# A change to a kernel

A Trainium2 kernel in raw Bass. Each change is traced through the code before it is run; then its result is given, and at the end why.

## The inputs

From the reference program:

~~~python
D_MODEL = 1024
BATCH = 1
SEQ = 256
DEPTH = 2
HEAD_DIM = 64
MIX_WIDTH = D_MODEL
MOBA_HEADS = 6
MLSTM_HEADS = 4
SWA_Q_HEADS = 6
SWA_KV_HEADS = 2
MOBA_WIDTH = MOBA_HEADS * HEAD_DIM
MLSTM_WIDTH = MLSTM_HEADS * HEAD_DIM
SWA_Q_WIDTH = SWA_Q_HEADS * HEAD_DIM
SWA_KV_WIDTH = SWA_KV_HEADS * HEAD_DIM
MOBA_BLOCK = 256
MOBA_TOPK = 3
MOBA_Q_CHUNK = 64
MLSTM_CHUNK = 64
CONV_WIDTH = 4
SWA_WINDOW = 128
ROPE_THETA = 10000.0
D_FF = 4 * D_MODEL
NORM_EPS = 1e-6
IN_SPLITS = (MOBA_WIDTH, MOBA_WIDTH, MOBA_WIDTH, SWA_Q_WIDTH, SWA_KV_WIDTH, SWA_KV_WIDTH, 2 * MLSTM_WIDTH, MLSTM_WIDTH, MLSTM_WIDTH, MLSTM_HEADS, MLSTM_HEADS)
IN_WIDTH = sum(IN_SPLITS)
GRID_W = 64
CTX_LEN = 256
N_Q_HEADS = 8
N_KV_HEADS = 2
GQA_GROUP = N_Q_HEADS // N_KV_HEADS
ATTN_WIDTH = N_Q_HEADS * HEAD_DIM
KV_WIDTH = N_KV_HEADS * HEAD_DIM
CONV_GROUPS = 4
CONV_WIDTH_2 = CONV_GROUPS * 64
CONV_K = 3
FOURIER_GROUPS = 4
FOURIER_GROUP_DIM = 64
N_BRANCHES = 3
D_FF_2 = 4 * D_MODEL
Q_BLOCK = 128
def setup_inputs(seed=0):
    out = dict(first_inputs(seed))
    for name, value in second_inputs(seed + 1).items():
        if name != "x":
            out[name + "_2"] = value
    return out
def setup_inputs(seed=0):
    import zlib
    import numpy as np
    out = dict(_drawn_inputs(seed))
    spreads = {}
    factors = {'conv_b': 4.109,
     'igate_b': 41.654,
     'mlstm_norm': 4.577,
     'moba_q_norm': 8.0,
     'moba_k_norm': 8.0,
     'swa_q_norm': 8.0,
     'swa_k_norm': 8.0,
     'swa_sinks': 3.645,
     'ctx_2': 8.0,
     'c_ctx_2': 3.045,
     'b_mod_2': 4.688,
     'g_norm1_2': 4.441,
     'g_norm2_2': 3.526,
     'g_q_2': 8.0,
     'g_k_2': 8.0}
    for name, (base, spread) in spreads.items():
        noise = np.random.default_rng([zlib.crc32(name.encode()), seed]).standard_normal(out[name].shape)
        drawn = base * np.exp(spread * noise) if base else spread * noise
        out[name] = __import__('jax').numpy.asarray(drawn.astype(out[name].dtype))
    for name, factor in factors.items():
        out[name] = (out[name] * factor).astype(out[name].dtype)
    return out
~~~

## The kernel

This version passes the check below. Parts that the changes do not touch are left out, as marked.

~~~python
from contextlib import ExitStack
import numpy as np
import concourse.bass as bass
from concourse import mybir
F32 = mybir.dt.float32
F32R = mybir.dt.float32r
ALU = mybir.AluOpType
ACT = mybir.ActivationFunctionType
AX_X = mybir.AxisListType.X
P = 128
D = 1024
KT = D // P
S = 256
NT = S // P
DEPTH = 2
DH = 64
FF = 4 * D
EPS = 1e-6
ISC = DH ** -0.5
# ... lines 20 to 32 left out
N_IN2 = B_G + 3 * D
QH, KVH = 8, 2
# ... lines 35 to 44 stand in the diff
N_F, N_Q, N_K, N_V = 0, 256, 768, 896
M_SH, M_SC, M_GT = (0, 24), (8, 32), (16, 40)
class Pass:
    def __init__(self, p):
# ... lines 49 to 55 stand in the diff
        self.src = 3 * DEPTH + 4 * p + mini
        self.norm = 2 * DEPTH + 2 * p + mini
        self.pow = 4 * DEPTH + 3 * p + 2 * mini
        self.mlp = DEPTH + p
# ... lines 60 to 104 left out
def build(nc, a, out):
    with ExitStack() as ctx:
        at = [16512]
        def sb(name, shape, dt=F32, where=None):
            size = 4 * int(np.prod(shape[1:]))
            offset = at[0] if where is None else where
            if where is None:
                at[0] += (size + 31) // 32 * 32
            return nc.alloc_sbuf_tensor_at(name, shape, dt, offset=offset)
        def sem(name):
            return ctx.enter_context(nc.semaphore(name))
        RAW = sb("RAW", [P, RAW_N, CW])
        HI = sb("HI", [P, HL_N, CW], F32R)
        LO = sb("LO", [P, HL_N, CW], F32R)
        X = sb("X", [P, NT, D])
        AH = sb("AH", [P, KT, S], F32R)
        AL = sb("AL", [P, KT, S], F32R)
        at_yn = at[0]
        YN = sb("YN", [P, NT, D])
        at_z = at[0]
# ... lines 125 to 132 left out
        PAR = sb("PAR", [P, 256])
        MOD = sb("MOD", [P, DEPTH, 48, 2])
        GN = sb("GN", [P, DEPTH, 4, DH])
        MN = sb("MN", [P, DEPTH, ML_H * DH])
        IFB = sb("IFB", [P, DEPTH, 2 * ML_H])
# ... lines 138 to 144 stand in the diff
        RS = sb("RS", [P, 64])
        NHALF = sb("NHALF", [P, 64])
# ... lines 147 to 177 left out
        DG = sb("DG", [P, NT, ML_H, P], F32, at_ptm)
        SG = sb("SG", [P, 4, S], F32, at_ptm)
# ... lines 180 to 186 stand in the diff
        A12 = sb("A12", [P, 2, 2, S], F32, at_yn)
        YA = sb("YA", [P, NT, 512], F32, at_yn + 4096)
        UB = sb("UB", [P, 3, 2, S], F32, at_pm)
        TM = sb("TM", [P, 2, 512], F32, at_pt)
# ... lines 191 to 193 left out
        CTX = sb("CTX", [P, NT, D])
# ... lines 195 to 198 left out
        GTB = sb("GTB", [P, D])
# ... lines 200 to 207 left out
        PS = ctx.enter_context(nc.psum_tensor("PS", [P, 8, 512], F32))
        s_cst = sem("constants_loaded")
        s_xin = sem("x_loaded")
        s_raw = [sem(f"raw_loaded_{i}") for i in range(RAW_N)]
        s_hi = sem("chunk_high_done")
        s_lo = sem("chunk_split_done")
# ... lines 214 to 222 stand in the diff
        s_cs = sem("silu_c")
        s_av = sem("act_chain")
# ... lines 225 to 228 left out
        s_src = sem("transpose_source")
        s_tp = sem("transposed")
        s_thi = sem("activation_high")
        s_tlo = sem("activation_low")
# ... lines 233 to 236 left out
        s_qtc = sem("qk_transposed_copied")
        s_s = sem("scores")
        s_sm = sem("scores_masked")
        s_nb = sem("row_max")
        s_e = sem("exp_done")
        s_pt = sem("probs_transposed")
        s_pe = sem("probs_copied")
        s_o = sem("head_output")
        s_oe = sem("head_output_copied")
# ... lines 246 to 275 left out
        s_scl = sem("norm_scales")
# ... lines 277 to 300 left out
        def tiled(w, l, r, kt, c, n):
            return w[l, r:r + kt * P, c:c + n].rearrange("(a p) n -> p a n", p=P)
        def mlp_chunks(up, down, l):
            for i in range(4):
# ... lines 305 to 307 left out
                for j in (2 * i, 2 * i + 1):
                    for h in range(2):
                        yield tiled(down, l, 512 * j, 4, 512 * h, 512), 4, 512
# ... lines 311 to 318 stand in the diff
            for c in (C_LQK, C_LQK + 256):
# ... lines 320 to 327 stand in the diff
        def chunks2(q):
# ... lines 329 to 334 stand in the diff
            yield tiled(w, l, 0, KT, B_K, 256), KT, 256
            for j in range(6):
                yield from halves(w, l, B_G + 512 * j)
            for name in ("w_conv_out_2", "w_four_out_2"):
# ... lines 339 to 349 stand in the diff
        @block.sync
        def _(sp):
            sp.dma_start(X[:, :, :], a["x"][0].rearrange("(t p) d -> p t d", p=P)).then_inc(s_xin, 16)
            def load(c, k, src, kt, n):
                sp.wait_ge(s_lo, c + 1)
# ... lines 355 to 375 stand in the diff
                    load(c, c, src, kt, n)
            sp.wait_ge(s_out, 16)
        @block.gpsimd
        def _(pool):
# ... lines 380 to 389 left out
            pool.wait_ge(s_src, 3 * DEPTH - 1)
# ... lines 391 to 399 left out
        def _(act):
            def cast(dst, src):
                return nc.scalar.copy(dst, src)
            chain = [0]
            def link(ins):
                chain[0] += 1
                ins.then_inc(s_av, 1)
                act.wait_ge(s_av, chain[0])
            n_cst = [0]
            def const(dst, src):
# ... lines 410 to 415 stand in the diff
            const(PR0[72:80, :], a["c_ctx_2"].rearrange("(k p) -> k p", p=P))
            const(PR0[80:112, :], a["conv_w"].rearrange("l j (k p) -> (l j k) p", p=P))
            const(PR0[112:120, :], a["conv_b"].rearrange("l (k p) -> (l k) p", p=P))
# ... lines 419 to 430 left out
            assert n_cst[0] == N_CONST
            act.wait_ge(s_par, 1)
            cast(PAR[:, 0:120], PS[:, 6, 0:120])
# ... lines 434 to 439 stand in the diff
                n = chunk_words(k)
                cast(HI[:, k % HL_N, 0:n], RAW[:, k % RAW_N, 0:n]).then_inc(s_hi, 1)
            def ahead(c):
                if c + SPLIT_LEAD < NCH:
                    split(c + SPLIT_LEAD, c + SPLIT_LEAD)
# ... lines 445 to 448 left out
            def high(n, scale=None, shift=None, steps=range(4)):
                for s in steps:
                    act.wait_ge(s_tp, n + s - steps[0] + 1)
                    dst = AH[:, 2 * s:2 * s + 2, :].rearrange("p a n -> p (a n)")
                    if scale is None:
                        cast(dst, PS[:, 6 + s % 2, :]).then_inc(s_thi, 1)
# ... lines 455 to 461 left out
                    cast(dst, TMP[:, s % 2, :]).then_inc(s_thi, 1)
            def copy_group(pair, c, dst, n):
                act.wait_ge(s_used, c + 1 + HL_N)
# ... lines 465 to 471 stand in the diff
                        if j < 4:
                            act.wait_ge(s_used, c + 8 * i + j + 1 + HL_N)
                            nc.scalar.activation(RL[:, j % 2, :], PS[:, 4 + (u + j) % 2, :], ACT.Relu).then_inc(s_rl, 1)
                            act.wait_ge(s_rl, 16 * q + 4 * i + j + 1)
                            nc.scalar.activation(HIDH[:, j // 2, 2 * (j % 2):2 * (j % 2) + 2, :].rearrange("p a n -> p (a n)"),
                                                 RL[:, j % 2, :], ACT.Square).then_inc(s_hh, 1)
# ... lines 478 to 490 stand in the diff
                        copy_group(k // 2 % 2, c0 + k, Z[:, :, 512 * (k // 2):512 * (k // 2) + 512], 512)
                    if k == 3:
                        act.wait_ge(s_gfree, g0 + 4)
                        nc.scalar.activation(QK[:, :, 0:12, :].rearrange("p t h d -> p t (h d)"),
                                             Z[:, :, 0:768], ACT.Square)
                    if k == 6:
                        copy_group(1, c0 + k, Z[:, :, 1536:1792], 256)
                        act.wait_ge(s_gfree, g0 + 6)
                        nc.scalar.activation(QK[:, :, 12:NQK, :].rearrange("p t h d -> p t (h d)"),
                                             Z[:, :, C_SQ:C_SV], ACT.Square).then_inc(s_sq, 1)
                    if k in (7, 8):
                        act.wait_ge(s_used, c0 + k + 1 + HL_N)
                        j = k - 7
                        cast(XP[:, 2 * j:2 * j + 2, 3:3 + S],
                             PS[:, 4 + j, :].rearrange("p (a n) -> p a n", a=2)).then_inc(s_ufree, 1)
                    if k == 10:
                        copy_group(0, c0 + k, Z[:, :, Z_LV:Z_GATE], 512)
                        act.wait_ge(s_gfree, g0 + 7)
# ... lines 509 to 526 left out
                def head_out(h):
                    act.wait_ge(s_o, h0 + h + 1 + 2)
                    col = DH * h if h < MOBA_H else DH * (h + ML_H)
                    cast(YN[:, :, col:col + DH],
                         PS[:, 4 + h % 2, 0:128].rearrange("p (t d) -> p t d", t=2)).then_inc(s_oe, 1)
# ... lines 532 to 548 left out
                for j in range(3):
                    last = cast(PTM[:, j, :, :].rearrange("p a n -> p (a n)"), PS[:, 3 + j, :])
                last.then_inc(s_mtc, 1)
                nc.scalar.activation(Z[:, :, Z_LO:Z_GATE], Z[:, :, Z_LO:Z_GATE], ACT.Sigmoid).then_inc(s_so, 1)
# ... lines 553 to 566 stand in the diff
            def keys_out(qk, j, ctx):
                act.wait_ge(s_qt2, j + 1)
                cast(KTB[:, :, S * ctx:S * ctx + S],
                     PS[:, 6, :].rearrange("p (a n) -> p a n", a=2)).then_inc(s_qc2, 1)
            def gate_rows(n):
                act.wait_ge(s_gt, n + 1)
# ... lines 573 to 579 stand in the diff
                    high(q.t - 4, *norm_scale(q, 0, 1))
                    ahead(c0 - 1)
                    copy_group(1, c0 - 1, ZN[:, :, N_K:1024], 256)
                    act.wait_ge(s_gfree, q.g + 2)
# ... lines 584 to 588 left out
                    cast(QK2[:, :, 11, :], QK2[:, :, 8, :]).then_inc(s_qw2, 1)
                    keys_out(q.qk - 1, 3 * (q.qk - 1), 1)
                else:
# ... lines 592 to 597 stand in the diff
                    if k < 3:
                        act.wait_ge(s_used, c0 + k + 1 + HL_N)
                        cast(UB[:, k, :, :].rearrange("p a n -> p (a n)"), PS[:, 4 + (q.u + k) % 2, :]).then_inc(s_ufree, 1)
# ... lines 601 to 604 left out
                    if k == 6:
                        copy_group(0, c0 + k, ZN[:, :, N_K:1024], 256)
                        act.wait_ge(s_gfree, g0 + 3 + 2)
# ... lines 608 to 614 left out
                    if k == 7:
                        act.wait_ge(s_fy, q.p + 1)
                        cast(YF[:, :, :].rearrange("p a n -> p (a n)"), PS[:, 6, :]).then_inc(s_fyc, 1)
                    if k >= 8 and k % 2 == 0:
                        j = k // 2 - 4
                        act.wait_ge(s_used, c0 + k + 1 + HL_N)
# ... lines 621 to 623 left out
                    if k == 9:
                        act.wait_ge(s_qk2, q.qk + 1)
                        cast(QK2[:, :, 10, :], QK2[:, :, 9, :])
                        cast(QK2[:, :, 11, :], QK2[:, :, 8, :]).then_inc(s_qw2, 1)
# ... lines 628 to 632 left out
                    for v in units(k):
# ... lines 634 to 640 left out
                        if v >= 4:
                            h, t = divmod(v - 4, 2)
                            act.wait_ge(s_o2, q.att + v - 4 + 1 + 2)
                            cast(YA[:, t, DH * h:DH * h + DH], PS[:, 2 + v % 2, 0:DH]).then_inc(s_oe2, 1)
                act.wait_ge(s_yc, q.p + 1)
                act.wait_ge(s_fyc, q.p + 1)
                act.wait_ge(s_used, c0 + 19 + HL_N)
                cast(AH[:, 0:2, :], YC[:, :, :])
                cast(AH[:, 2:4, :], YF[:, :, :]).then_inc(s_yh, 1)
                high(q.t + 4, steps=(2, 3))
                for k in range(19, 23):
# ... lines 652 to 664 stand in the diff
        @block.vector
        def _(dve):
            chain = [0]
            def link(ins):
                chain[0] += 1
# ... lines 670 to 684 stand in the diff
                tt(LO[:, k % HL_N, 0:n], RAW[:, k % RAW_N, 0:n], HI[:, k % HL_N, 0:n].bitcast(F32),
                   ALU.subtract).then_inc(s_lo, 1)
            def ahead(c):
                if c + SPLIT_LEAD < NCH:
                    split(c + SPLIT_LEAD, c + SPLIT_LEAD)
            def norm(n, m, src):
                dve.wait_ge(s_ss, n + 1)
                ts(MS[:, 0:2], SSQ[:, :], 1.0 / D, EPS, ALU.mult, ALU.add).then_inc(s_ms, 1)
# ... lines 693 to 695 left out
                last.then_inc(s_src, 1)
            def low(n, scaled, steps=range(4)):
                for s in steps:
                    dve.wait_ge(s_thi, n + s - steps[0] + 1)
                    full = TMP[:, s % 2, :] if scaled else PS[:, 6 + s % 2, :]
                    tt(AL[:, 2 * s:2 * s + 2, :].rearrange("p a n -> p (a n)"), full,
                       AH[:, 2 * s:2 * s + 2, :].rearrange("p a n -> p (a n)").bitcast(F32),
                       ALU.subtract).then_inc(s_tlo, 1)
            def add_group(c, half, res=X, gate=None, g=None):
                dve.wait_ge(s_used, c + 1 + HL_N)
                cols = slice(512 * half, 512 * half + 512)
                src = [PS[:, 2 * half + t, :] for t in range(NT)]
                if gate is not None:
                    dve.wait_ge(s_gfree, g + 2)
                    for t in range(NT):
                        last = tt(TM[:, t, :], src[t], gate[:, cols], ALU.mult)
                    link(last)
                    src = [TM[:, t, :] for t in range(NT)]
# ... lines 714 to 720 stand in the diff
                        if j < 4:
                            cols = 2 * (j % 2)
                            hid = HIDH[:, j // 2, cols:cols + 2, :].rearrange("p a n -> p (a n)")
                            dve.wait_ge(s_rl, 16 * q + 4 * i + j + 1)
                            stt(U2[:, j % 2, :], PS[:, 4 + (u + j) % 2, :], 0.0, RL[:, j % 2, :], ALU.max,
                                ALU.mult).then_inc(s_ufree, 1)
                            dve.wait_ge(s_ufree, u + 4 * i + j + 1 + 2)
# ... lines 728 to 741 stand in the diff
                    ahead(c0 + k)
                    if k == 7:
# ... lines 744 to 746 left out
                        ts(MS[:, 0:2 * NQK], MS[:, 0:2 * NQK], 1.0 / DH, EPS, ALU.mult, ALU.add).then_inc(s_ms, 1)
# ... lines 748 to 865 left out
                ts(MS[:, 0:8], MS[:, 0:8], 1.0 / DH, EPS, ALU.mult, ALU.add).then_inc(s_ms, 1)
                dve.wait_ge(s_rs, 4 * l + 3)
                link(tt(hm, hm, RS[:, 0:8].rearrange("p (t h) -> p t h", t=NT).unsqueeze(3)
                        .to_broadcast((P, NT, ML_H, DH)), ALU.mult))
# ... lines 870 to 897 stand in the diff
                w = NT * (10 - h1)
                link(nc.vector.tensor_reduce(MS[:, 0:w].rearrange("p (t h) -> p t h", t=NT), QK2[:, :, h1:10, :],
                                             AX_X, ALU.add))
                ts(MS[:, 0:w], MS[:, 0:w], 1.0 / DH, EPS, ALU.mult, ALU.add).then_inc(s_ms, 1)
            def head_norm(q, m, h1, signal):
# ... lines 903 to 912 left out
                last.then_inc(s_qk2, 1) if signal else link(last)
            def gate_diagonals(q, n, factor):
                gt = MOD[:, q.layer, M_GT[n]:M_GT[n] + 8, q.stream]
                last = stt(DGB[:, :, :], gt.unsqueeze(2).to_broadcast((P, 8, P)), factor,
# ... lines 917 to 924 stand in the diff
                    head_squares(q, q.qk - 1, 8)
# ... lines 926 to 931 stand in the diff
                        dve.wait_ge(s_ufree, q.u + 3 + 2)
                        link(tt(CXP[:, :, 1:1 + S], UB[:, 1, :, :], UB[:, 2, :, :], ALU.mult))
# ... lines 934 to 978 left out
                last.then_inc(s_src, 1)
                low(q.t + 4, False, (2, 3))
                for k in range(19, 23):
                    b, halfs = ((0, (0, 1)), (1, (0, 1)), (2, (0,)), (2, (1,)))[k - 19]
                    ahead(c0 + k)
                    for half in halfs:
                        if b < 2 and half == 0:
                            dve.wait_ge(s_bg, 2 * q.p + b + 1)
                        else:
                            dve.wait_ge(s_used, c0 + k + 1 + HL_N)
# ... lines 989 to 993 left out
                        last.then_inc(s_gfree, 1)
                        if b > 0:
                            dve.wait_ge(s_gfree, g0 + 9 + 2 * b + half + 1 + 2)
                            for t in range(NT):
                                last = tt(M2[:, t, cols], M2[:, t, cols], TM[:, t, :], ALU.add)
                            if b == 2 and half == 1:
                                last.then_inc(s_src, 1)
                            else:
                                link(last)
# ... lines 1003 to 1028 stand in the diff
                    pe.wait_ge(s_tlo, n + s + 1)
                    for k in range(2):
                        for t in range(NT):
# ... lines 1032 to 1038 stand in the diff
                hi = HI[:, k % HL_N, 0:kt * n].rearrange("p (a n) -> p a n", a=kt)
                lo = LO[:, k % HL_N, 0:kt * n].rearrange("p (a n) -> p a n", a=kt)
                return hi, lo
            def tokens_out(c, k, bank, kt, n, ah, al, first, last):
                arrived(c)
                hi, lo = slot(k, kt, n)
                for t in range(NT):
                    o = PS[:, bank + t, 0:n]
                    for j in range(kt):
                        th, tl = ah[:, j, 128 * t:128 * t + 128], al[:, j, 128 * t:128 * t + 128]
                        mm(o, th, hi[:, j, :], start=first and j == 0, stop=False)
                        mm(o, th, lo[:, j, :], start=False, stop=False)
                        ins = mm(o, tl, hi[:, j, :], start=False, stop=last and j == kt - 1)
                ins.then_inc(s_used, 1)
            def features_out(c, k, bank, ah, al):
                arrived(c)
                hi, lo = slot(k, KT, 256)
# ... lines 1056 to 1062 left out
                ins.then_inc(s_used, 1)
            def group(g, c, k, n=512):
                pe.wait_ge(s_gfree, g + 1)
                for h in range(2):
# ... lines 1067 to 1088 stand in the diff
                tokens_out(c0 + 6, 6, 2, KT, 256, AH, AL, True, True)
                for j in range(2):
                    pe.wait_ge(s_ufree, u0 + j + 1)
                    features_out(c0 + 7 + j, 7 + j, 4 + j, AH, AL)
                group(g0 + 4, c0 + 9, 9)
                pe.wait_ge(s_gfree, g0 + 6)
                tokens_out(c0 + LAST1, LAST1, 2, KT, 8, AH, AL, True, True)
                pe.wait_ge(s_qsw, l + 1)
                for j in range(6):
                    pe.wait_ge(s_qtc, 6 * l + j + 1)
                    for k in range(2 if j < 5 else 1):
                        for t in range(NT):
# ... lines 1101 to 1105 left out
                pe.wait_ge(s_qtc, 6 * l + 6 + 2)
                pe.wait_ge(s_gfree, g0 + 6 + 2)
                pe.wait_ge(s_ufree, u0 + 2 + 2)
                def scores(h):
# ... lines 1110 to 1116 left out
                    pe.wait_ge(s_sm, h0 + h + 1)
                    mm(PS[:, h % 2, 0:128], q[:, 0:128], k[:, 0:128], start=True, stop=True)
                    mm(PS[:, h % 2, 128:384], q[:, 128:256], k, start=True, stop=True).then_inc(s_s, 1)
                def turn(h):
                    pe.wait_ge(s_e, h0 + h + 1)
                    pe.wait_ge(s_pe, h0 + h + 1)
# ... lines 1123 to 1151 left out
                pe.wait_ge(s_oe, h0 + 12 + 2)
# ... lines 1153 to 1166 left out
                for h in range(ML_H):
                    o0, o1 = PS[:, 6, 65 * h:65 * h + 65], PS[:, 7, 65 * h:65 * h + 65]
                    mm(o0, PTM[:, 0, h, :], V65[:, 0, h, :], start=True, stop=True)
# ... lines 1170 to 1192 stand in the diff
                    for k in range(2):
                        for t in range(NT):
# ... lines 1195 to 1198 left out
            def gate_rows(n):
                pe.wait_ge(s_dgb, n + 1)
                for j in range(2):
                    last = mm(PS[:, 6 + j, :], ONES, DGB[:, 4 * j:4 * j + 4, :].rearrange("p k n -> p (k n)"),
# ... lines 1203 to 1217 stand in the diff
                pe.wait_ge(s_gfree, g0 + 1)
                tokens_out(c0 + 3, c0 + 3, 0, KT, 256, AH, AL, True, True)
                pe.wait_ge(s_gfree, g0 + 2)
                for h in range(2):
                    half_group(c0 + 4 + h, c0 + 4 + h, 1, h)
                pe.wait_ge(s_gfree, g0 + 3)
# ... lines 1224 to 1231 left out
                for k in range(7, 19):
                    if k % 2:
                        pe.wait_ge(s_gfree, g0 + 3 + (k - 7) // 2 + 2)
# ... lines 1235 to 1248 left out
                    for v in units(k):
# ... lines 1250 to 1263 left out
                        if v >= 4:
# ... lines 1265 to 1267 left out
                            for j in range(n // 128):
                                last = mm(PS[:, 2 + v % 2, 0:DH], PTS[:, v % 2, 128 * j:128 * j + 128],
# ... lines 1270 to 1276 stand in the diff
                    arrived(c)
                    hi, lo = slot(c, 2, D)
                    for half in range(2):
                        pe.wait_ge(s_gfree, g0 + 9 + 2 * b + half + (2 if b == 0 and half == 0 else 1))
# ... lines 1281 to 1287 left out
                        last.then_inc(s_used if half else s_bg, 1)
                for half in range(2):
# ... lines 1290 to 1306 stand in the diff
          "w_four_out_2", "w_attn_out_2", "w_o_2", "w_ff1_2", "w_ff2_2"]
def kernel(**inputs):
# ... lines 1309 to 1311 left out
    arrays, args = {}, {}
    for name in INPUTS:
        v = np.ascontiguousarray(inputs[name])
        arrays[f"in_{name}"] = v
        args[name] = nc.dram_tensor(f"in_{name}", v.shape, mybir.dt.from_np(v.dtype), kind="ExternalInput").ap()
# ... lines 1317 to 1322 stand in the diff
~~~

## The check

Each version is built for the chip and then run in the instruction-level simulator with its race detector on. The run must end, and the outputs must be finite and agree with the reference within bounds. A version can fail by a data race, a semaphore race, a deadlock, NaN or inf, wrong values, a read of memory that it has not written, or a refusal by the build. The simulator fills memory that was never written with NaN and refuses most reads of bytes that still belong to an earlier tile.

## Change 1, to the kernel above

~~~diff
--- before.py
+++ after.py
@@ -35,10 +35,11 @@
 RAW_N, HL_N = 2, 4
 CW = 2048
 SPLIT_LEAD = 3
-CH1 = 48
+MODC = 4
+CH1 = 60
 GR1 = 10
 UC1 = 18
-LAST1 = 11
+LAST1 = MODC + 11
 CH2 = 59
 GR2 = 19
 UC2 = 19
@@ -49,7 +50,12 @@
         self.p, self.layer, self.stream = p, (0, 0, 1)[p], (1, 0, 0)[p]
         mini = p == 2
         self.mini = mini
-        self.c = CH1 * DEPTH + CH2 * p + mini
+        self.c = CH1 * DEPTH + (CH2 + 3 * MODC) * p + mini
+        self.mod = 0 if mini else MODC
+        self.mg = 12 + 6 * p
+        m = self.mod
+        self.c_in, self.c_br, self.c_o, self.c_mlp = (self.c + m, self.c + m + 19, self.c + 2 * m + 23,
+                                                      self.c + 3 * m + 27)
         self.g = GR1 * DEPTH + GR2 * p + mini
         self.u = UC1 * DEPTH + UC2 * p
         self.t = 12 * DEPTH + 14 * p + 4 * mini
@@ -138,7 +144,10 @@
         SK = sb("SK", [P, DEPTH, SWA_H])
         NSK = sb("NSK", [P, DEPTH, SWA_H])
         GQ2 = sb("GQ2", [P, DEPTH, 2, DH])
-        CS = sb("CS", [P, KT, 2])
+        CS = sb("CS", [P, 2, KT])
+        C4 = sb("C4", [P, KT, 4], F32R)
+        ROWS = sb("ROWS", [P, 512])
+        SEL = sb("SEL", [4, 2])
         SGC = sb("SGC", [P, 16])
         SSQ = sb("SSQ", [P, 2])
         MS = sb("MS", [P, 64])
@@ -180,7 +189,6 @@
         SO = sb("SO", [P, NT, ML_H * DH], F32, at_ptm)
         HIDH = sb("HIDH", [P, 2, 4, S], F32R, at_z)
         HIDL = sb("HIDL", [P, 2, 4, S], F32R, at_z + 8192)
-        WM = sb("WM", [P, 2, CW], F32, at_z + 16384)
         GA = sb("GA", [P, NT, 3 * D], F32, at_z)
         ZN = sb("ZN", [P, NT, 1024], F32, at_z + 24576)
         M2 = sb("M2", [P, NT, D], F32, at_z + 24576)
@@ -214,9 +222,11 @@
         s_used = sem("chunk_used")
         s_gfree = sem("group_evacuated")
         s_ufree = sem("ubank_evacuated")
-        s_mod = [sem(f"wmod_loaded_{i}") for i in range(2)]
-        s_modu = sem("wmod_used")
+        s_mrow = sem("mod_rows_copied")
+        s_mcol = sem("mod_columns")
         s_modc = sem("mod_copied")
+        s_c4 = sem("silu_c_split")
+        s_sel = sem("selector_loaded")
         s_init = sem("pool_constants")
         s_par = sem("params_transposed")
         s_parc = sem("params_copied")
@@ -311,8 +321,12 @@
         def halves(w, l, c):
             for h in range(2):
                 yield tiled(w, l, 512 * h, 4, c, 512), 4, 512
+        def mod_chunks(l, g):
+            for j in (g, g + 1):
+                yield from halves(a["w_mod_2"], l, 512 * j)
         def chunks1(l):
             w = a["w_in"]
+            yield from mod_chunks(0, 6 * l)
             for c in (0, 512, 1024):
                 yield from halves(w, l, c)
             yield tiled(w, l, 0, KT, 1536, 256), KT, 256
@@ -320,8 +334,10 @@
                 yield tiled(w, l, 0, KT, c, 256), KT, 256
             yield from halves(w, l, C_LV)
             yield tiled(w, l, 0, KT, C_GATE, 8), KT, 8
+            yield from mod_chunks(0, 6 * l + 2)
             for c in (0, 512):
                 yield from halves(a["w_out"], l, c)
+            yield from mod_chunks(0, 6 * l + 4)
             yield from mlp_chunks(a["w_up"], a["w_down"], l)
         def chunk_words(k):
             return KT * 8 if k < CH1 * DEPTH and k % CH1 == LAST1 else CW
@@ -329,6 +345,8 @@
             w, l = a["w_in_2"], q.layer
             if q.mini:
                 yield tiled(w, l, 0, KT, B_K, 256), KT, 256
+            if q.mod:
+                yield from mod_chunks(1, 6 * q.p)
             for c in (0, 256, 512, B_F):
                 yield tiled(w, l, 0, KT, c, 256), KT, 256
             yield from halves(w, l, B_Q)
@@ -339,11 +357,15 @@
                 yield tiled(a[name], l, 0, 2, 0, D), 2, D
             for j in range(2):
                 yield tiled(a["w_attn_out_2"], l, 0, 4, 512 * j, 512), 4, 512
+            if q.mod:
+                yield from mod_chunks(1, 6 * q.p + 2)
             for j in range(2):
                 yield from halves(a["w_o_2"], l, 512 * j)
+            if q.mod:
+                yield from mod_chunks(1, 6 * q.p + 4)
             yield from mlp_chunks(a["w_ff1_2"], a["w_ff2_2"], l)
-        NCH = CH1 * DEPTH + CH2 * 3 + 1
         LP = PASSES[-1]
+        NCH = LP.c + CH2
         def units(k):
             return range(2 * (k - 10), 2 * (k - 10) + (4 if k == 18 else 2)) if k >= 10 else ()
         block = ctx.enter_context(nc.Block())
@@ -355,21 +377,11 @@
                 dst = RAW[:, k % RAW_N, 0:kt * n].rearrange("p (a n) -> p a n", a=kt)
                 sp.dma_start(dst, src).then_inc(s_raw[k % RAW_N], 16)
             for l in range(DEPTH):
-                m = 0
                 for k, (src, kt, n) in enumerate(chunks1(l)):
                     load(CH1 * l + k, k, src, kt, n)
-                    if l == DEPTH - 1 and k == 16:
+                    if l == DEPTH - 1 and k == 24:
                         sp.wait_ge(s_src, 3 * l + 2)
                         sp.dma_start(CTX[:, :, :], a["ctx_2"][0].rearrange("(t p) d -> p t d", p=P)).then_inc(s_ctx, 16)
-                    if k >= 16:
-                        i, j = divmod(k - 16, 8)
-                        if j in (1, 3, 4, 5, 6, 7):
-                            if m == 0:
-                                sp.wait_ge(s_src, 3 * l + 2)
-                            sp.wait_ge(s_modu, 24 * l + m + 1)
-                            sp.dma_start(WM[:, m % 2, :].rearrange("p (a n) -> p a n", a=KT),
-                                         tiled(a["w_mod_2"], l, 0, KT, 256 * m, 256)).then_inc(s_mod[m % 2], 16)
-                            m += 1
             for q in PASSES:
                 for k, (src, kt, n) in enumerate(chunks2(q)):
                     c = q.c - q.mini + k
@@ -410,6 +422,7 @@
                 act.dma_start(dst, src).then_inc(s_cst, 16)
                 n_cst[0] += 1
             const(CT[:, :], a["constants"])
+            const(SEL[:, :], a["selector"])
             for name, row, n in (("ln1", 0, 16), ("ln2", 16, 16), ("g_norm1_2", 32, 16), ("g_norm2_2", 48, 16)):
                 const(PR0[row:row + n, :], a[name].rearrange("l (k p) -> (l k) p", p=P))
             const(PR0[64:72, :], a["c_2"].rearrange("l (k p) -> (l k) p", p=P))
@@ -434,6 +447,8 @@
             cast(PAR[:, 128:236], PS[:, 7, 0:108]).then_inc(s_parc, 1)
             act.wait_ge(s_parc, 1)
             nc.scalar.activation(SGC[:, :], PAR[:, 64:80], ACT.Sigmoid).then_inc(s_cs, 1)
+            act.wait_ge(s_cs, 2)
+            cast(C4[:, :, 0:2], CS[:, :, :].rearrange("p s k -> p k s")).then_inc(s_c4, 1)
             def split(c, k):
                 act.wait_ge(s_raw[k % RAW_N], 16 * (c // RAW_N + 1))
                 act.wait_ge(s_used, c + 1)
@@ -465,7 +480,15 @@
                 for t in range(NT):
                     last = cast(dst[:, t, :], PS[:, 2 * pair + t, 0:n])
                 last.then_inc(s_gfree, 1)
-            def mlp(q, c, u, ahead):
+            def modulation(g, c):
+                for j in range(MODC):
+                    ahead(c + j)
+                    if j % 2:
+                        act.wait_ge(s_used, c + j + 1 + HL_N)
+                        if g + j // 2 > 0:
+                            act.wait_ge(s_mcol, g + j // 2)
+                        cast(ROWS[0:4, :], PS[0:4, 4 + j // 2, :]).then_inc(s_mrow, 1)
+            def mlp(q, c, u):
                 for i in range(4):
                     for j in range(8):
                         ahead(c + 8 * i + j)
@@ -478,13 +501,14 @@
             for c in range(SPLIT_LEAD):
                 split(c, c)
             for l in range(DEPTH):
-                c0, g0, u0, t0, h0 = CH1 * l, GR1 * l, UC1 * l, 3 * l, 12 * l
+                c0, g0, u0, t0, h0 = CH1 * l + MODC, GR1 * l, UC1 * l, 3 * l, 12 * l
                 if l == 0:
                     act.wait_ge(s_xin, 16)
                 else:
                     act.wait_ge(s_gfree, g0 + 2)
                 sum_squares(X)
                 high(4 * t0, lambda k: PAR[:, 8 * l + k:8 * l + k + 1])
+                modulation(6 * l, c0 - MODC)
                 for k in range(12):
                     ahead(c0 + k)
                     if k in (1, 3, 5):
@@ -553,14 +577,15 @@
                 act.wait_ge(s_h, l + 1)
                 nc.scalar.activation(CV[:, 0:2, :], HM[:, :, :], ACT.Square).then_inc(s_hsq, 1)
                 high(4 * t0 + 4)
+                modulation(6 * l + 2, c0 + 12)
                 for k in range(12, 16):
-                    ahead(c0 + k)
+                    ahead(c0 + MODC + k)
                 act.wait_ge(s_gfree, g0 + 8 + 2)
                 sum_squares(X)
                 high(4 * t0 + 8, lambda k: PAR[:, 16 + 8 * l + k:17 + 8 * l + k])
-                mlp(l, c0 + 16, u0 + 2, ahead)
+                modulation(6 * l + 4, c0 + MODC + 16)
+                mlp(l, c0 + 2 * MODC + 16, u0 + 2)
             act.wait_ge(s_ctx, 16)
-            act.wait_ge(s_scl, 1)
             def norm_scale(q, n, stream):
                 return (lambda k: SCL[:, q.layer, n, k, stream:stream + 1],
                         lambda k: MOD[:, q.layer, M_SH[n] + k, stream:stream + 1])
@@ -573,7 +598,8 @@
                 cast(GTB[:, 0:512], PS[:, 6, :])
                 cast(GTB[:, 512:1024], PS[:, 7, :]).then_inc(s_gtc, 1)
             for q in PASSES:
-                c0, g0, R = q.c, q.g, CTX if q.stream else X
+                c0, g0, R = q.c_in, q.g, CTX if q.stream else X
+                act.wait_ge(s_scl, q.layer + 1)
                 if q.mini:
                     act.wait_ge(s_gfree, q.g - 1 + 2)
                     sum_squares(CTX)
@@ -592,6 +618,8 @@
                     act.wait_ge(s_gfree, q.g + 2)
                 sum_squares(R)
                 high(q.t, *norm_scale(q, 0, q.stream))
+                if q.mod:
+                    modulation(q.mg, q.c)
                 qt0 = 3 * q.p + (1 if q.mini else 0)
                 for k in range(19):
                     ahead(c0 + k)
@@ -652,13 +680,17 @@
                     ahead(c0 + k)
                 high(q.t + 6)
                 gate_rows(2 * q.p)
-                for k in range(23, 27):
-                    ahead(c0 + k)
+                if q.mod:
+                    modulation(q.mg + 2, q.c_br + 4)
+                for k in range(4):
+                    ahead(q.c_o + k)
                 act.wait_ge(s_gfree, g0 + 17 + 2)
                 sum_squares(R)
                 high(q.t + 10, *norm_scale(q, 1, q.stream))
                 gate_rows(2 * q.p + 1)
-                mlp(q.mlp, c0 + 27, q.u + 3, ahead)
+                if q.mod:
+                    modulation(q.mg + 4, q.c_o + 4)
+                mlp(q.mlp, q.c_mlp, q.u + 3)
             act.wait_ge(s_gfree, LP.g + GR2 + 2)
             act.dma_start(out[0].rearrange("(t p) d -> p t d", p=P), X[:, :, :]).then_inc(s_out, 16)
             act.wait_ge(s_out, 16)
@@ -670,15 +702,16 @@
                 ins.then_inc(s_dv, 1)
                 dve.wait_ge(s_dv, chain[0])
             tt, ts, stt = nc.vector.tensor_tensor, nc.vector.tensor_scalar, nc.vector.scalar_tensor_tensor
-            for s, n in ((s_lo, RAW_N), (s_used, HL_N), (s_gfree, 2), (s_ufree, 2), (s_tlo, 2), (s_modu, 2),
-                         (s_modc, 1), (s_qtc, 2), (s_sm, 2), (s_pt, 2), (s_pe, 2), (s_o, 2), (s_oe, 2),
+            for s, n in ((s_lo, RAW_N), (s_used, HL_N), (s_gfree, 2), (s_ufree, 2), (s_tlo, 2), (s_qtc, 2), (s_sm, 2), (s_pt, 2), (s_pe, 2), (s_o, 2), (s_oe, 2),
                          (s_qc2, 2), (s_e2, 2), (s_t2, 2), (s_p2, 2), (s_o2, 2), (s_oe2, 2)):
                 dve.sem_inc(s, n)
             dve.wait_ge(s_cst, 16 * N_CONST)
             link(ts(NSK[:, :, :], SK[:, :, :], -1.0, None, ALU.mult))
             dve.wait_ge(s_cs, 1)
-            tt(CS[:, :, :].rearrange("p k s -> p s k"), PAR[:, 64:80].rearrange("p (s k) -> p s k", s=2),
-               SGC[:, :].rearrange("p (s k) -> p s k", s=2), ALU.mult).then_inc(s_cs, 1)
+            tt(CS[:, :, :].rearrange("p s k -> p (s k)"), PAR[:, 64:80], SGC[:, :], ALU.mult).then_inc(s_cs, 1)
+            dve.wait_ge(s_c4, 1)
+            tt(C4[:, :, 2:4], CS[:, :, :].rearrange("p s k -> p k s"), C4[:, :, 0:2].bitcast(F32),
+               ALU.subtract).then_inc(s_c4, 1)
             def split(c, k):
                 dve.wait_ge(s_hi, c + 1)
                 n = chunk_words(k)
@@ -714,7 +747,16 @@
                 for t in range(NT):
                     last = tt(res[:, t, cols], src[t], res[:, t, cols], ALU.add)
                 last.then_inc(s_gfree, 1)
-            def mlp(q, c, u, modulation=None):
+            def modulation(l, g, c):
+                for j in range(MODC):
+                    ahead(c + j)
+                for j in (g, g + 1):
+                    dve.wait_ge(s_mcol, j + 1)
+                    k = 4 * (j % 12)
+                    tt(MOD[:, l, k:k + 4, :], PS[:, 4 + j % 2, 0:8].rearrange("p (c s) -> p c s", s=2),
+                       PAR[:, 128 + 48 * l + k:132 + 48 * l + k].unsqueeze(2).to_broadcast((P, 4, 2)),
+                       ALU.add).then_inc(s_modc, 1)
+            def mlp(q, c, u):
                 for i in range(4):
                     for j in range(8):
                         ahead(c + 8 * i + j)
@@ -728,14 +770,13 @@
                             dve.wait_ge(s_hh, 16 * q + 4 * i + j + 1)
                             tt(HIDL[:, j // 2, cols:cols + 2, :].rearrange("p a n -> p (a n)"),
                                U2[:, j % 2, :], hid.bitcast(F32), ALU.subtract).then_inc(s_hl, 1)
-                    if modulation is not None:
-                        modulation(i)
             for c in range(SPLIT_LEAD):
                 split(c, c)
             for l in range(DEPTH):
-                c0, g0, u0, t0, h0 = CH1 * l, GR1 * l, UC1 * l, 3 * l, 12 * l
+                c0, g0, u0, t0, h0 = CH1 * l + MODC, GR1 * l, UC1 * l, 3 * l, 12 * l
                 norm(2 * l, 4 * l, X)
                 low(4 * t0, True)
+                modulation(0, 6 * l, c0 - MODC)
                 runs = ((QK[:, :, 0:12, :], Z[:, :, 0:768]), (QK[:, :, 12:NQK, :], Z[:, :, C_SQ:C_SV]))
                 runs = [(q, z.rearrange("p t (h d) -> p t h d", d=DH)) for q, z in runs]
                 for k in range(12):
@@ -870,28 +911,25 @@
                 tt(YN[:, :, MOBA_H * DH:(MOBA_H + ML_H) * DH], HM[:, :, :],
                    MN[:, l:l + 1, :].to_broadcast((P, NT, ML_H * DH)), ALU.mult).then_inc(s_src, 1)
                 low(4 * t0 + 4, False)
+                modulation(0, 6 * l + 2, c0 + 12)
                 for k in range(12, 16):
-                    ahead(c0 + k)
+                    ahead(c0 + MODC + k)
                     if k % 2:
-                        add_group(c0 + k, (k - 12) // 2)
+                        add_group(c0 + MODC + k, (k - 12) // 2)
                 norm(2 * l + 1, 4 * l + 3, X)
                 low(4 * t0 + 8, True)
-                def modulation(i):
-                    dve.wait_ge(s_modu, 24 * l + 6 * i + 6 + 2)
-                    tt(MOD[:, l, 12 * i:12 * i + 12, :], PS[:, 6, 0:24].rearrange("p (c s) -> p c s", s=2),
-                       PAR[:, 128 + 48 * l + 12 * i:140 + 48 * l + 12 * i].unsqueeze(2).to_broadcast((P, 12, 2)),
-                       ALU.add).then_inc(s_modc, 1)
-                mlp(l, c0 + 16, u0 + 2, modulation)
+                modulation(0, 6 * l + 4, c0 + MODC + 16)
+                mlp(l, c0 + 2 * MODC + 16, u0 + 2)
                 for half in range(2):
-                    add_group(c0 + 46 + half, half)
-            dve.wait_ge(s_modc, 4 * DEPTH + 1)
-            for l in range(DEPTH):
+                    add_group(c0 + 2 * MODC + 46 + half, half)
+            def norm_scales(l):
+                dve.wait_ge(s_modc, 12 * l + 12)
                 for n in range(2):
                     g = PAR[:, 32 + 16 * n + 8 * l:40 + 16 * n + 8 * l].unsqueeze(2).to_broadcast((P, KT, 2))
                     stt(SCL[:, l, n, :, :], MOD[:, l, M_SC[n]:M_SC[n] + 8, :], 1.0, g, ALU.add, ALU.mult)
-                last = ts(GQ2[:, l, 0, :], GQ2[:, l, 0, :], ISC, None, ALU.mult)
-            link(last)
-            nc.vector.engine_nop().then_inc(s_scl, 1)
+                ts(GQ2[:, l, 0, :], GQ2[:, l, 0, :], ISC, None, ALU.mult).then_inc(s_scl, 1)
+                dve.wait_ge(s_scl, l + 1)
+            norm_scales(0)
             dve.wait_ge(s_pad, 1)
             def head_squares(q, n, h1):
                 dve.wait_ge(s_sq2, n + 1)
@@ -917,8 +955,9 @@
                            IDM.unsqueeze(1).to_broadcast((P, 8, P)), ALU.mult, ALU.mult)
                 last.then_inc(s_dgb, 1)
             for q in PASSES:
-                c0, g0, R = q.c, q.g, CTX if q.stream else X
+                c0, g0, R = q.c_in, q.g, CTX if q.stream else X
                 if q.mini:
+                    norm_scales(1)
                     norm(q.norm - 1, q.pow - 2, CTX)
                     low(q.t - 4, True)
                     ahead(c0 - 1)
@@ -926,6 +965,8 @@
                     head_norm(q, q.pow - 1, 8, True)
                 norm(q.norm, q.pow, R)
                 low(q.t, True)
+                if q.mod:
+                    modulation(1, q.mg, q.c)
                 for k in range(19):
                     ahead(c0 + k)
                     if k == 3:
@@ -1003,26 +1044,30 @@
                 dve.wait_ge(s_src, q.src + 3)
                 gate_diagonals(q, 0, 0.5)
                 low(q.t + 6, False)
+                if q.mod:
+                    modulation(1, q.mg + 2, q.c_br + 4)
                 dve.wait_ge(s_gtc, 2 * q.p + 1)
-                for k in range(23, 27):
-                    ahead(c0 + k)
-                    if k % 2 == 0:
-                        add_group(c0 + k, (k - 23) // 2, R, GTB, g0 + 15 + (k - 23) // 2)
+                for k in range(4):
+                    ahead(q.c_o + k)
+                    if k % 2:
+                        add_group(q.c_o + k, k // 2, R, GTB, g0 + 15 + k // 2)
                 norm(q.norm + 1, q.pow + 2, R)
                 dve.wait_ge(s_gfree, g0 + 17 + 2)
                 gate_diagonals(q, 1, 1.0)
                 low(q.t + 10, True)
-                mlp(q.mlp, c0 + 27, q.u + 3)
+                if q.mod:
+                    modulation(1, q.mg + 4, q.c_o + 4)
+                mlp(q.mlp, q.c_mlp, q.u + 3)
                 dve.wait_ge(s_gtc, 2 * q.p + 2)
                 for half in range(2):
-                    add_group(c0 + 57 + half, half, R, GTB, g0 + 17 + half)
+                    add_group(q.c_mlp + 30 + half, half, R, GTB, g0 + 17 + half)
         @block.tensor
         def _(pe):
             mm = nc.tensor.matmul
             pe.wait_ge(s_cst, 16 * N_CONST)
             nc.tensor.transpose(PS[:, 6, 0:120], PR0[0:120, :], IDM[0:120, 0:120])
             nc.tensor.transpose(PS[:, 7, 0:108], PR1[0:108, :], IDM[0:108, 0:108]).then_inc(s_par, 1)
-            pe.wait_ge(s_cs, 2)
+            pe.wait_ge(s_c4, 2)
             def transposes(source, n, src, steps=range(4)):
                 pe.wait_ge(s_src, source + 1)
                 for s in range(len(steps)):
@@ -1032,7 +1077,9 @@
                             last = nc.tensor.transpose(PS[:, 6 + s % 2, 256 * k + 128 * t:256 * k + 128 * t + 128],
                                                        src[:, t, 128 * (2 * s + k):128 * (2 * s + k) + 128], IDM)
                     last.then_inc(s_tp, 1)
-                pe.wait_ge(s_tlo, n + len(steps) + 2)
+                return n + len(steps)
+            def split_done(steps):
+                pe.wait_ge(s_tlo, steps + 2)
             def arrived(c):
                 pe.wait_ge(s_lo, c + 1 + RAW_N)
             def slot(k, kt, n):
@@ -1067,22 +1114,38 @@
                     half_group(c + h, k + h, g % 2, h, n)
             def half_group(c, k, pair, h, n=512):
                 tokens_out(c, k, 2 * pair, 4, n, AH[:, 4 * h:4 * h + 4, :], AL[:, 4 * h:4 * h + 4, :], h == 0, h == 1)
-            def mlp(q, c, u, modulation=lambda i, m: None):
+            def modulation(g, c, u, ts):
+                pe.wait_ge(s_ufree, u + 2)
+                for j in range(MODC):
+                    arrived(c + j)
+                    hi, lo = slot(c + j, 4, 512)
+                    for k in range(4):
+                        w, o = C4[:, 4 * (j % 2) + k, :], PS[0:4, 4 + j // 2, :]
+                        mm(o, w, hi[:, k, :], start=j % 2 == 0 and k == 0, stop=False)
+                        last = mm(o, w, lo[:, k, :], start=False, stop=j % 2 == 1 and k == 3)
+                    last.then_inc(s_used, 1)
+                for j in range(2):
+                    pe.wait_ge(s_mrow, g + j + 1)
+                    for k in range(4):
+                        last = mm(PS[:, 4 + j, 2 * k:2 * k + 2], ROWS[0:4, 128 * k:128 * k + 128], SEL[:, :],
+                                  start=True, stop=True)
+                    last.then_inc(s_mcol, 1)
+                split_done(ts)
+                pe.wait_ge(s_modc, g + 2)
+            def mlp(q, c, u):
                 for i in range(4):
                     for j in range(4):
                         pe.wait_ge(s_ufree, u + 4 * i + j + 1)
                         features_out(c + 8 * i + j, c + 8 * i + j, 4 + (u + j) % 2, AH, AL)
-                        if j % 2:
-                            modulation(i, j // 2)
                     for j in range(4):
                         b = j // 2
                         pe.wait_ge(s_hl, 16 * q + 4 * i + 2 * b + 2)
                         tokens_out(c + 8 * i + 4 + j, c + 8 * i + 4 + j, 2 * (j % 2), 4, 512, HIDH[:, b, :, :],
                                    HIDL[:, b, :, :], i == 0 and b == 0, i == 3 and b == 1)
-                        modulation(i, 2 + j)
             for l in range(DEPTH):
-                c0, g0, u0, t0, h0 = CH1 * l, GR1 * l, UC1 * l, 3 * l, 12 * l
-                transposes(t0, 4 * t0, YN)
+                c0, g0, u0, t0, h0 = CH1 * l + MODC, GR1 * l, UC1 * l, 3 * l, 12 * l
+                ts = transposes(t0, 4 * t0, YN)
+                modulation(6 * l, c0 - MODC, u0, ts)
                 for j in range(3):
                     group(g0 + j, c0 + 2 * j, 2 * j)
                 pe.wait_ge(s_gfree, g0 + 4)
@@ -1170,23 +1233,14 @@
                     mm(o1, PTM[:, 1, h, :], V65[:, 0, h, :], start=True, stop=False)
                     last = mm(o1, PTM[:, 2, h, :], V65[:, 1, h, :], start=False, stop=True)
                 last.then_inc(s_mo, 1)
-                transposes(t0 + 1, 4 * t0 + 4, YN)
+                ts = transposes(t0 + 1, 4 * t0 + 4, YN)
+                modulation(6 * l + 2, c0 + 12, u0 + 2, ts)
                 for j in range(2):
-                    group(g0 + 6 + j, c0 + 12 + 2 * j, 12 + 2 * j)
-                transposes(t0 + 2, 4 * t0 + 8, YN)
+                    group(g0 + 6 + j, c0 + MODC + 12 + 2 * j, 12 + 2 * j)
+                ts = transposes(t0 + 2, 4 * t0 + 8, YN)
+                modulation(6 * l + 4, c0 + MODC + 16, u0 + 2, ts)
                 pe.wait_ge(s_gfree, g0 + 8 + 2)
-                def modulation(i, m):
-                    if m == 0:
-                        pe.wait_ge(s_modc, 4 * l + i + 1)
-                    pe.wait_ge(s_mod[m % 2], 16 * (12 * l + 3 * i + m // 2 + 1))
-                    w = WM[:, m % 2, :].rearrange("p (a n) -> p a n", a=KT)
-                    for b in range(2):
-                        o = 4 * m + 2 * b
-                        for k in range(KT):
-                            last = mm(PS[:, 6, o:o + 2], w[:, k, 128 * b:128 * b + 128], CS[:, k, :],
-                                      start=k == 0, stop=k == KT - 1)
-                    last.then_inc(s_modu, 1)
-                mlp(l, c0 + 16, u0 + 2, modulation)
+                mlp(l, c0 + 2 * MODC + 16, u0 + 2)
             def turn_heads(n, steps):
                 for j, (h, bank) in enumerate(steps):
                     pe.wait_ge(s_qc2, n + j + (2 if len(steps) == 1 or j == 2 else 1))
@@ -1203,15 +1257,18 @@
                               start=True, stop=True)
                 last.then_inc(s_gt, 1)
             for q in PASSES:
-                c0, g0 = q.c, q.g
+                c0, g0 = q.c_in, q.g
                 qt0 = 3 * q.p + (1 if q.mini else 0)
                 if q.mini:
-                    transposes(q.src - 1, q.t - 4, YN)
+                    split_done(transposes(q.src - 1, q.t - 4, YN))
                     pe.wait_ge(s_gfree, g0 - 1 + 2)
                     tokens_out(c0 - 1, c0 - 1, 2, KT, 256, AH, AL, True, True)
                     pe.wait_ge(s_qw2, q.qk)
                     turn_heads(qt0 - 1, ((8, 6),))
-                transposes(q.src, q.t, YN)
+                ts = transposes(q.src, q.t, YN)
+                if q.mod:
+                    modulation(q.mg, q.c, q.u, ts)
+                split_done(ts)
                 for k in range(3):
                     pe.wait_ge(s_ufree, q.u + k + 1)
                     features_out(c0 + k, c0 + k, 4 + (q.u + k) % 2, AH, AL)
@@ -1270,7 +1327,7 @@
                                           VB[:, j + 2 * q.stream, DH * (h // 4):DH * (h // 4) + DH],
                                           start=j == 0, stop=j == n // 128 - 1)
                             last.then_inc(s_o2, 1)
-                transposes(q.src + 1, q.t + 4, YA, (2, 3))
+                split_done(transposes(q.src + 1, q.t + 4, YA, (2, 3)))
                 pe.wait_ge(s_yl, q.p + 1)
                 for b in range(2):
                     c = c0 + 19 + b
@@ -1290,17 +1347,23 @@
                     pe.wait_ge(s_gfree, g0 + 13 + half + 1)
                     c = c0 + 21 + half
                     tokens_out(c, c, 2 * half, 4, 512, AH[:, 4:8, :], AL[:, 4:8, :], True, True)
-                transposes(q.src + 2, q.t + 6, M2)
+                ts = transposes(q.src + 2, q.t + 6, M2)
+                if q.mod:
+                    modulation(q.mg + 2, q.c_br + 4, q.u + 3, ts)
+                split_done(ts)
                 gate_rows(2 * q.p)
                 for half in range(2):
                     pe.wait_ge(s_gfree, g0 + 15 + half + 1)
                     for h in range(2):
-                        half_group(c0 + 23 + 2 * half + h, c0 + 23 + 2 * half + h, half, h)
-                transposes(q.src + 3, q.t + 10, YN)
+                        half_group(q.c_o + 2 * half + h, q.c_o + 2 * half + h, half, h)
+                ts = transposes(q.src + 3, q.t + 10, YN)
+                if q.mod:
+                    modulation(q.mg + 4, q.c_o + 4, q.u + 3, ts)
+                split_done(ts)
                 gate_rows(2 * q.p + 1)
                 pe.wait_ge(s_gfree, g0 + 17 + 2)
-                mlp(q.mlp, c0 + 27, q.u + 3)
-N_CONST = 21
+                mlp(q.mlp, q.c_mlp, q.u + 3)
+N_CONST = 22
 INPUTS = ["x", "ln1", "w_in", "conv_w", "conv_b", "igate_b", "fgate_b", "mlstm_norm", "moba_q_norm", "moba_k_norm",
           "swa_q_norm", "swa_k_norm", "swa_sinks", "w_out", "ln2", "w_up", "w_down", "c_2", "ctx_2", "c_ctx_2",
           "w_mod_2", "b_mod_2", "g_norm1_2", "g_norm2_2", "w_in_2", "w_conv_2", "g_q_2", "g_k_2", "w_conv_out_2",
@@ -1317,6 +1380,9 @@
     table = shape_constants()
     arrays["constants"] = table
     args["constants"] = nc.dram_tensor("constants", table.shape, F32, kind="ExternalInput").ap()
+    pairs = np.tile(np.eye(2, dtype=np.float32), (2, 1))
+    arrays["selector"] = pairs
+    args["selector"] = nc.dram_tensor("selector", pairs.shape, F32, kind="ExternalInput").ap()
     out = nc.dram_tensor("out", (1, S, D), F32, kind="ExternalOutput").ap()
     build(nc, args, out)
     return run_bass_kernel_spmd(nc, [arrays], core_ids=[0]).results[0]["out"]
~~~

### Trace

1. The diff, hunk by hunk:
- Constants: `MODC = 4`, `CH1` 48→60, `LAST1` 11→`MODC + 11` = 15. `Pass` gains `mod`, `mg`, `c_in`, `c_br`, `c_o`, `c_mlp`.
- Buffers: `CS` becomes [P, 2, KT]. `C4` (F32R, 128 B), `ROWS` (2048 B) and `SEL` [4, 2] are new; `WM` goes.
- Semaphores: `s_mod`, `s_modu` go; `s_mrow`, `s_mcol`, `s_c4`, `s_sel` come.
- Chunk generators: `mod_chunks` puts four `w_mod_2` chunks ahead of three parts of each layer or full pass. `NCH = LP.c + CH2`.
- SP: the separate WM loads go; the CTX load moves to k = 24.
- ACT: `SEL` load, `C4` high half, `modulation` (banks 4, 5 to `ROWS`), per-layer `s_scl` wait, `c0` moved by `MODC`.
- DVE: preset of `s_modu` and `s_modc` removed, `C4` low half, `modulation` into `MOD`, `norm_scales(l)`, chunk numbers moved.
- PE: `transposes` returns a count and `split_done` waits; a new `modulation`; `c0 = CH1 * l + MODC`.
- Host: `N_CONST = 22` and the selector array.

2. Chunk stream of layer 0. `chunks1` yields 0-3 mod, 4-9 the three halved groups, 10 for column 1536, 11-12 for LQK, 13-14 for LV, 15 for `C_GATE` with n = 8, then 16-19 mod, 20-23 `w_out`, 24-27 mod, 28-59 the MLP. The total is 12 + 48 = 60 = `CH1`. `chunk_words` tests `k % CH1 == LAST1`, that is 15, which is the gate chunk with 64 words per partition. That use of `LAST1` is consistent.

3. `C4` and `SEL`. Does anything read them early? ACT does `cast(C4[:, :, 0:2], ...)` after `act.wait_ge(s_cs, 2)`; DVE writes columns 2:4 after `s_c4` is 1; PE waits `pe.wait_ge(s_c4, 2)`. `SEL` is one of the constant loads, and PE waits `16 * N_CONST`; the count rises by one with one new `const`. Closed.

4. First `modulation(0, 0, 0, ts)` on PE with c = 0. `s_ufree` is preset to 2, so the wait passes. j = 0, 1 accumulate into `PS[0:4, 4, :]` and j = 2, 3 into bank 5, with `start` only on j even, k = 0. C4 slices are [128, 4] and the moving operand is [128, 512], one bank. ACT at j = 1 waits `s_used` ≥ 1+1+4 = 6, so two chunks are used, and copies rows to `ROWS`; `s_mrow` = 1. PE then writes `PS[:, 4, 0:8]` from `ROWS` and `SEL`; `s_mcol` = 1. ACT at j = 3 waits `s_used` ≥ 8 and `s_mcol` ≥ 1 before rewriting `ROWS`, so the single buffer is safe. DVE reads bank 4 after `s_mcol` ≥ 1 and bank 5 after `s_mcol` ≥ 2. PE leaves after `s_modc` ≥ 2.

5. Values in step 4. Rows 0, 1 hold the high part for the two streams, rows 2, 3 the low part; `SEL` is two stacked 2×2 identities, so it adds the pairs. `MOD[:, l, k:k+4, :]` with k = 4·(j % 12) covers 48 entries over twelve groups. Right.

6. Can the split run ahead during modulation? ACT's `ahead(3)` runs `split(6)`, which waits `s_used` ≥ 7, so chunks 0-2 are used (preset 4 plus 3). PE uses them without needing chunk 6. No cycle here.

7. Layer 0 body on PE, c0 = 4. `group(g0 + j, c0 + 2 * j, 2 * j)` takes chunks 4-9 with slots from k = 0..5; since c0 is a multiple of 4, slot `k % HL_N` agrees with the slot that `split(c, c)` filled. `tokens_out(c0 + 6, 6, ...)` uses chunk 10, slot 2; the two `features_out` use 11 and 12, slots 3 and 0; `group(g0 + 4, c0 + 9, 9)` uses 13 and 14, slots 1 and 2. All agree. Chunks used so far: 0-14, so `s_used` = 4 + 15 = 19.

8. The next `tokens_out` on PE is outside every hunk and stands unchanged: `tokens_out(c0 + LAST1, LAST1, 2, KT, 8, AH, AL, True, True)`. Before the change c0 = 0 and `LAST1` = 11 gave chunk 11. Now c0 = 4 already holds `MODC`, and `LAST1` = 15 holds it again, so c = 19. The slot is 15 % 4 = 3, which is where chunk 15 lies, so the operand bytes would be right; the question is the wait.

9. `arrived(19)` is `pe.wait_ge(s_lo, c + 1 + RAW_N)`, that is s_lo ≥ 22. `s_lo` is preset to `RAW_N` = 2 and DVE adds one per split chunk, so 22 means that chunks 0 to 19 are all split. Can chunk 19 be split while PE stands there? DVE's split waits `s_hi` ≥ 20, and ACT's split of 19 has `act.wait_ge(s_used, c + 1)`, that is ≥ 20, ahead of its cast. `s_used` is 19 and its next increment is the last instruction of this same `tokens_out`. The PE queue cannot go past its wait. This is a cycle: PE waits for the low part of chunk 19, which waits for its high part, which waits for chunk 15 to be used by PE.

10. A second look from the program order of ACT and DVE. Their `for k in range(12)` loops call `ahead(c0 + k)`, at most `ahead(15)`, which splits 18. `s_lo` then tops out at 19 + 2 = 21. Chunk 19 is split only by `ahead(16)`, the first call of `modulation(6 * l + 2, c0 + 12)`. On both engines that stands after the layer's attention and mLSTM work; on ACT also after `high(4 * t0 + 4)`, which needs PE transposes. So the wait is short by exactly one on every schedule. Lines left out there could not lift the `s_used` condition, since the `tokens_out` completion is the needed increment.

11. Remaining places, briefly. `s_used`, `s_lo` and the other counters are not cleared in printed lines. SP's wait at k = 24 needs `s_src` ≥ 5 in layer 1, produced from chunks up to 15 of that layer, so it adds no cycle of its own. A full pass has 59 + 12 chunks; `c_in` = c + 4, `c_br` + 4 = c + 27, `c_o` = c + 31, `c_o` + 4 = c + 35, `c_mlp` = c + 39, matching the generator. `add_group(q.c_mlp + 30 + half, ...)` matches the old 57 and 58. `norm_scales(1)` waits `s_modc` ≥ 24, reached after pass 0's three modulations. `ROWS`, `C4` and `SEL` add about 2.2 KiB; the space total cannot be formed.

12. Weighing. The new row and column path through banks 4 and 5 is ordered, and nothing found before the gate projection of layer 0 reads early or races. The double count of `MODC` in `c0 + LAST1` stops PE in the first layer regardless of timing: it asks for `s_lo` of 22 where at most 21 can be reached, and chunk 19 needs this very instruction group to finish. The forecast is a deadlock.

Verdict before the run: it deadlocks (chance of passing: 2 in 100).

### Result

The version deadlocked.

~~~text
DeadlockException: Deadlock detected!
simulate(): machine quiescent with 64 timeline(s) still parked — deadlock:
  core 0 I-176: parked on SemWait { wait: SyncWait { sync_type: semaphore, id: 105, ant_name: Some("chunk_split_done"), wait_mode: sem_ge_imm, wait_value: Some(22), wait_reg: None }, receive_overhead_ns: 0 }
  core 0 I-3310: parked on SemWait { wait: SyncWait { sync_type: semaphore, id: 132, ant_name: Some("scores"), wait_mode: sem_ge_imm, wait_value: Some(1), wait_reg: None }, receive_overhead_ns: 11 }
  core 0 I-5989: parked on SemWait { wait: SyncWait { sync_type: semaphore, id: 105, ant_name: Some("chunk_split_done"), wait_mode: sem_ge_imm, wait_value: Some(22), wait_reg: None }, receive_overhead_ns: 29 }
~~~

## Trying a fix

Steps 8 to 10 hold: PE stands at "chunk_split_done" ≥ 22, since `c0` and `LAST1` both contain `MODC`. `LAST1` should be relative to `c0`. A second cycle lies in the passes: ACT's `gate_rows` precedes `modulation`, while PE needs ACT's `s_mrow` before its own `gate_rows`.

~~~diff
--- before.py
+++ after.py
@@ -40,5 +40,5 @@
 GR1 = 10
 UC1 = 18
-LAST1 = MODC + 11
+LAST1 = 11
 CH2 = 59
 GR2 = 19
@@ -341,5 +341,5 @@
             yield from mlp_chunks(a["w_up"], a["w_down"], l)
         def chunk_words(k):
-            return KT * 8 if k < CH1 * DEPTH and k % CH1 == LAST1 else CW
+            return KT * 8 if k < CH1 * DEPTH and k % CH1 == MODC + LAST1 else CW
         def chunks2(q):
             w, l = a["w_in_2"], q.layer
@@ -680,7 +680,7 @@
                     ahead(c0 + k)
                 high(q.t + 6)
-                gate_rows(2 * q.p)
                 if q.mod:
                     modulation(q.mg + 2, q.c_br + 4)
+                gate_rows(2 * q.p)
                 for k in range(4):
                     ahead(q.c_o + k)
@@ -688,7 +688,7 @@
                 sum_squares(R)
                 high(q.t + 10, *norm_scale(q, 1, q.stream))
-                gate_rows(2 * q.p + 1)
                 if q.mod:
                     modulation(q.mg + 4, q.c_o + 4)
+                gate_rows(2 * q.p + 1)
                 mlp(q.mlp, q.c_mlp, q.u + 3)
             act.wait_ge(s_gfree, LP.g + GR2 + 2)
~~~

PE now asks for chunk 4 + 11 = 15 in slot 3, and `chunk_words` still marks chunk 15 as short. Any left-out use of `LAST1` next to `c0` likely becomes right as well. In the passes ACT, like PE, finishes the modulation before the gate rows, and DVE waits for `s_gtc` only afterwards. The risk is a hidden fault in left-out bank or buffer waits. A pass is likely. Chance of passing: 82 in 100.

The patched version passed the check.

The run confirms both reorderings and the index repair only together; no hunk was run alone, and the patched version was not run on a chip. The messages report only the first cycle. The second is read from the printed code, since the run that deadlocked stopped in layer 0, before the passes. The patch cures both cycles. It keeps the modulation chunks and places ACT's gate-row copies after its modulation in full passes, giving up their earlier position. Printed lines show no other place to mend. The remark on further uses of `LAST1` was a guess at left-out lines.

## Why change 1 failed

A wait in an engine's queue can only be met by work that does not stand behind that wait. This is the code's counter arithmetic, and a chip would hang too. Before the change `c0` was `CH1 * l`, with no offset, so `c0 + LAST1` added the position once.

The second cycle follows the same rule across two queues: two engines hang when each waits in its first step for a signal that the other gives only in its second step, behind its own wait. PE's order is `modulation`, then `gate_rows`; ACT's was the reverse, with its `gate_rows` waiting for `s_gt`. Before the change no modulation stood in the passes, so PE's `gate_rows` did not stand behind a wait for `s_mrow`.

The trace in hindsight. The forecast of the version was right. Steps 8 to 10 decided it, and the passing run of the patched version agrees with them.

Step 11 is false in "reached after pass 0's three modulations": with two groups per modulation, `s_modc` is 12 + 6 = 18 after pass 0 and reaches 24 only after pass 1. The wait still closes, because `norm_scales(1)` stands in the mini pass, p = 2.

Step 11 also checked the chunk offsets of the passes but not ACT's order of `gate_rows` and `modulation` against PE's, and so missed the second deadlock. The patched version does not have it.

To carry over. When chunks are inserted into a counted stream, check whether each index adds the offset once for each block inserted ahead of it, including in unchanged lines that use a changed constant. Then compare the order of each new step with its neighbours on every engine that shares it, and look for two waits of which each is met only by work behind the other.
